# A change to a kernel

A Trainium2 kernel in Tile. Each change is traced through the code before it is run; then its result is given, and at the end why.

## The inputs

From the reference program:

~~~python
D_MODEL = 1024
BATCH = 1
SEQ = 256
DEPTH = 2
N_EVEN = (DEPTH + 1) // 2
N_ODD = DEPTH // 2
D_FF = 2816
N_MOD = 9
EPS = 1e-6
ATT_HEADS = 4
ATT_QK_DIM = 64
ATT_V_DIM = 2 * ATT_QK_DIM
QK_COLS = ATT_HEADS * 2 * ATT_QK_DIM
ATT_WIDTH = ATT_HEADS * ATT_V_DIM
Q_BLOCK = 128
POOL_WINDOWS = (2, 4, 8, 16)
POOL_GROUPS = len(POOL_WINDOWS)
POOL_WIDTH = D_MODEL // 2
POOL_GROUP_DIM = POOL_WIDTH // POOL_GROUPS
AB_IN_WIDTH = 2 * QK_COLS + ATT_WIDTH + POOL_WIDTH
MIX_WIDTH = ATT_WIDTH + POOL_WIDTH
CONV_WIDTH = D_MODEL
CONV_K = 3
kernel_name = "hybrid_diffattn_pool_shortconv_macaron_adaln"
_drawn_inputs = setup_inputs
def setup_inputs(seed: int = 0) -> dict:
    key = jax.random.key(seed)
    ks = jax.random.split(key, 24)
    f32 = jnp.float32
    def nrm(k, shape, scale):
        return jax.random.normal(k, shape, f32) * scale
    D = D_MODEL
    return {
        "x": nrm(ks[0], (BATCH, SEQ, D), 1.0),
        "c": nrm(ks[1], (BATCH, D), 1.0),
        "norm_g": 1.0 + nrm(ks[2], (DEPTH, 3, D), 0.05),
        "w_ada": nrm(ks[3], (DEPTH, D, N_MOD * D), D ** -0.5),
        "b_ada": nrm(ks[4], (DEPTH, N_MOD * D), 0.02),
        "ffn_wg": nrm(ks[5], (DEPTH, 2, D, D_FF), D ** -0.5),
        "ffn_wu": nrm(ks[6], (DEPTH, 2, D, D_FF), D ** -0.5),
        "ffn_wd": nrm(ks[7], (DEPTH, 2, D_FF, D), D_FF ** -0.5),
        "w_in_ab": nrm(ks[8], (N_EVEN, D, AB_IN_WIDTH), D ** -0.5),
        "qk_norm_g": 1.0 + nrm(ks[9], (N_EVEN, 2, ATT_QK_DIM), 0.05),
        "lambda_q1": nrm(ks[10], (N_EVEN, ATT_QK_DIM), 0.1),
        "lambda_k1": nrm(ks[11], (N_EVEN, ATT_QK_DIM), 0.1),
        "lambda_q2": nrm(ks[12], (N_EVEN, ATT_QK_DIM), 0.1),
        "lambda_k2": nrm(ks[13], (N_EVEN, ATT_QK_DIM), 0.1),
        "subln_g": 1.0 + nrm(ks[14], (N_EVEN, ATT_V_DIM), 0.05),
        "pool_w": nrm(ks[15], (N_EVEN, POOL_GROUPS, POOL_GROUP_DIM, POOL_GROUP_DIM), POOL_GROUP_DIM ** -0.5),
        "pool_scale": 1.0 + nrm(ks[16], (N_EVEN, POOL_WIDTH), 0.1),
        "w_out_ab": nrm(ks[17], (N_EVEN, MIX_WIDTH, D), MIX_WIDTH ** -0.5),
        "w_in_c": nrm(ks[18], (N_ODD, D, 3 * CONV_WIDTH), D ** -0.5),
        "conv_w": nrm(ks[19], (N_ODD, CONV_K, CONV_WIDTH), CONV_K ** -0.5),
        "w_out_c": nrm(ks[20], (N_ODD, CONV_WIDTH, D), CONV_WIDTH ** -0.5),
    }
def setup_inputs(seed=0):
    import zlib
    import numpy as np
    out = dict(_drawn_inputs(seed))
    spreads = {}
    factors = {'qk_norm_g': 4.14, 'lambda_q1': 8.0, 'lambda_q2': 3.016, 'subln_g': 2.844}
    for name, (base, spread) in spreads.items():
        noise = np.random.default_rng([zlib.crc32(name.encode()), seed]).standard_normal(out[name].shape)
        drawn = base * np.exp(spread * noise) if base else spread * noise
        out[name] = __import__('jax').numpy.asarray(drawn.astype(out[name].dtype))
    for name, factor in factors.items():
        out[name] = (out[name] * factor).astype(out[name].dtype)
    return out
~~~

## The kernel

This version passes the check below. Parts that the changes do not touch are left out, as marked.

~~~python
import math
from contextlib import ExitStack
import concourse.bass as bass
import concourse.tile as tile
from concourse import mybir
from concourse.masks import make_identity
from concourse._compat import with_exitstack
F32 = mybir.dt.float32
F32R = mybir.dt.float32r
BF16 = mybir.dt.bfloat16
I32 = mybir.dt.int32
AF = mybir.ActivationFunctionType
ALU = mybir.AluOpType
AX = mybir.AxisListType
PSUM = bass.MemoryType.PSUM
ENG = mybir.EngineType
P = 128
D = 1024
T = 256
TX = T + 2
KT = D // P
# ... lines 22 to 30 left out
UBUF = 5
HBUF = 6
POOL_EVERY = 4
RAW_UNITS = 7
WARM = 3
NEG = -1.0e30
ADAB, RAWB = 4, 4
RATE, LATENCY = 0.36e6, 2.0
COST, COST_MM, BURST = 0.6, 0.109, 1.5
LANDED = 8.0
ODELAY = (3, 1)
DTICK = 1.0
# ... lines 43 to 48 stand in the diff
        self.pe, self.raw, self.post, self.lo, self.ticks, self.enter = pe, raw, post, lo, ticks, enter
        self.cost = (COST if raw is None else 24 * COST_MM) if cost is None else cost * COST_MM
        self.away, self.keep, self.hold, self.w = None, keep, 0.0, None
@with_exitstack
def trunk(ctx: ExitStack, tc: tile.TileContext, x, c, norm_g, w_ada, b_ada, ffn_wg, ffn_wu, ffn_wd,
          w_in_ab, qk_norm_g, lambda_q1, lambda_k1, lambda_q2, lambda_k2, subln_g, pool_w,
          pool_scale, w_out_ab, w_in_c, conv_w, w_out_c, out):
    nc = tc.nc
    const = ctx.enter_context(tc.tile_pool(name="const", bufs=1))
    rawp = ctx.enter_context(tc.tile_pool(name="rawp", bufs=RAWB))
    unitp = ctx.enter_context(tc.tile_pool(name="unitp", bufs=UBUF))
    hp = ctx.enter_context(tc.tile_pool(name="hp", bufs=1))
    scr = ctx.enter_context(tc.tile_pool(name="scr", bufs=2))
    adap = ctx.enter_context(tc.tile_pool(name="adap", bufs=ADAB))
    ps_u = ctx.enter_context(tc.tile_pool(name="ps_u", bufs=3, space=PSUM))
    ps_m = ctx.enter_context(tc.tile_pool(name="ps_m", bufs=1, space=PSUM))
    ps_a = ctx.enter_context(tc.tile_pool(name="ps_a", bufs=4, space=PSUM))
    ctx.enter_context(tc.manual_schedule(engines={ENG.PE, ENG.DVE, ENG.Activation, ENG.Pool, ENG.SP}))
    count = [0]
    def nm(s):
        count[0] += 1
        return f"{s}_{count[0]}"
    def banks2(tag):
        return [bank(ps_a, "acc") for _ in range(2)]
    def bank(pool, tag):
        if tag == "misc":
            pay()
        return pool.tile([P, 512], F32, name=nm(tag), tag=tag)
    stack = [None]
    def phase(name):
        if stack[0] is not None:
            stack[0].__exit__(None, None, None)
        stack[0] = tc.tile_pool(name=nm(name), bufs=1, reuse_waits="tile")
        return stack[0].__enter__()
# ... lines 83 to 89 stand in the diff
    nc.scalar.activation(out=cact, in_=c_sb, func=AF.Silu)
    ident = const.tile([P, P], F32, name="ident")
    make_identity(nc, ident)
    fold = const.tile([P, 64], F32, name="fold")
    nc.vector.tensor_tensor(out=fold, in0=ident[:, 0:64], in1=ident[:, 64:P], op=ALU.add)
    ones = const.tile([P, P], F32, name="ones")
    nc.gpsimd.memset(ones, 1.0)
    params = const.tile([P, 2 * P], F32, name="params")
    nb = NMOD * KT
    NOFF = nb
    BOFF = (0, P)
    COFF, PSOFF, SBOFF, QOFF = P + nb, P + nb + 24, P + nb + 28, P + nb + 29
# ... lines 102 to 107 left out
    def ada_reduce(pt, raw, h, n=P):
        nc.vector.tensor_reduce(out=raw[:, 4 * h:4 * h + 4], in_=pt[:, 0:4 * n].rearrange("p (t k) -> p t k", t=4),
                                axis=AX.X, op=ALU.add)
    def ada_turn(acc, pt, m=None):
        m = ident if m is None else m
        n = m.shape[1]
        for t in range(4):
            nc.tensor.matmul(pt[:, t * n:(t + 1) * n], lhsT=acc[:, t * P:(t + 1) * P], rhs=m, start=True, stop=True,
                             is_transpose=n == P, skip_group_check=True)
    def ada_done(layer, i, raw):
        m = const.tile([P, KT], F32, name=nm("mod"))
        b0 = BOFF[layer] + i * KT
        nc.vector.tensor_tensor(out=m, in0=raw, in1=params[:, b0:b0 + KT], op=ALU.add)
        mods[(layer, i)] = m
    def ada_mac(acc, w, k):
        if k == 0:
            nc.vector.tensor_scalar(out=acc, in0=w, scalar1=cact[:, 0:1], scalar2=None, op0=ALU.mult)
        else:
# ... lines 126 to 149 stand in the diff
        landed[0] = max(landed[0], clock[0]) + words * P * 4 / RATE
        return landed[0] + LATENCY
    def fetch():
        while pieces and len(fetched) < ADAB:
            layer, i, k = pieces.pop(0)
# ... lines 155 to 173 stand in the diff
        pay()
    need = [0]
    def schedule(upto, rate):
        def go():
            need[0] = upto
            pace[:] = rate
        return go
    def scale_vec(layer, j):
        v = const.tile([P, KT], F32, name=nm("gsc"))
        g0 = NOFF + (layer * 3 + j) * KT
        nc.vector.scalar_tensor_tensor(out=v, in0=mods[(layer, 3 * j + 1)], scalar=1.0,
# ... lines 185 to 192 left out
    def load_raw(src, nk, ncol):
        t = rawp.tile([P, SLOT], F32, name=nm("raw"), tag="raw")
# ... lines 195 to 197 left out
    class Load:
        def __init__(self, src, nk, ncol):
            self.args, self.v = (src, nk, ncol), None
        def get(self):
            if self.v is None:
# ... lines 203 to 212 left out
    def mm(ps, w, xs, start, stop, ks=None):
        wh, wl = w
        ks = range(len(xs)) if ks is None else ks
# ... lines 216 to 223 left out
    def split_act(pool, src, tag):
        hi = pool.tile([P, T], F32R, name=nm("ah"), tag=f"{tag}h")
        lo = pool.tile([P, T], F32R, name=nm("al"), tag=f"{tag}l")
        nc.scalar.copy(hi, src)
        def low():
            nc.vector.tensor_tensor(out=lo, in0=src, in1=hi.bitcast(F32), op=ALU.subtract)
        return (hi, lo), low
    steps, splits, lead_loads = [], [], []
    done = [0, 0, 0]
    def add(step):
        steps.append(step)
        return step
# ... lines 236 to 241 left out
    def home(s):
        if s.away is not None and HBUF:
            return s.away["pool"], "dw", HBUF
        return unitp, "w", UBUF
    def split_high(until):
        while done[0] < len(splits) and splits[done[0]].at + splits[done[0]].hold <= until:
            s = splits[done[0]]
            pool, tag, bufs = home(s)
            if live.get(tag, 0) >= bufs:
                break
            live[tag] = live.get(tag, 0) + 1
            r = s.raw()
            size = math.prod(r.shape[1:])
            hi = pool.tile([P, 1024 if s.away is None else size], F32R, name=nm("wh"), tag=tag + "h", bufs=bufs)
            nc.scalar.copy(shaped(hi, r), r)
            s.w = (r, hi)
            done[0] += 1
    def split_low(until, pool_until):
        while done[1] < done[0]:
            s = splits[done[1]]
            pool = (done[1] + 1) % POOL_EVERY == 0 if s.lo is None else s.lo == "pool"
            if s.at + s.hold > (pool_until if pool else until):
                break
            r, hi = s.w
            mem, tag, bufs = home(s)
            size = math.prod(r.shape[1:])
            lo = mem.tile([P, 1024 if s.away is None else size], F32R, name=nm("wl"), tag=tag + "l", bufs=bufs)
            done[1] += 1
            eng = nc.gpsimd if pool else nc.vector
            eng.tensor_tensor(out=shaped(lo, r), in0=r, in1=shaped(hi, r).bitcast(F32), op=ALU.subtract)
            s.w = [v[:, 0:size].rearrange("p (a b) -> p a b", a=r.shape[1]) for v in (hi, lo)]
    def plan():
        t = 0.0
        for s in steps:
            s.at = t
            t += s.cost
            if s.raw is not None:
                splits.append(s)
    def run():
        later, order, left, freed = {}, [], {}, {}
        for s in steps:
            if s.raw is not None:
                if s.raw.load not in left:
                    order.append(s.raw.load)
                    left[s.raw.load] = 0
                left[s.raw.load] += 1
        ahead = [0, 0]
        def loads():
            for d in splits[ahead[1]:done[1]]:
                left[d.raw.load] -= 1
            ahead[1] = done[1]
            while ahead[0] < len(order) and (ahead[0] < RAWB or left[order[ahead[0] - RAWB]] == 0):
                order[ahead[0]].get()
                ahead[0] += 1
        for i, s in enumerate(steps):
            clock[0] = s.at
            if s.enter is not None:
                s.enter()
            pay()
            split_high(s.at + LEAD[0])
            split_low(s.at + LEAD[1], s.at + LEAD[2])
            loads()
            for f in later.pop(i, ()):
                f()
            s.pe(s.w) if s.raw is not None else s.pe()
            if s.raw is not None:
                freed.setdefault(i + s.keep, []).append(home(s)[1])
            s.w = None
            for tag in freed.pop(i, ()):
# ... lines 311 to 318 stand in the diff
    def rsqrt(v, w, pool):
        s = scr.tile([P, 16], I32, name=nm("rs_s"), tag="rs_t")[:, 0:w]
        y = scr.tile([P, 16], F32, name=nm("rs_y"), tag="rs_y")[:, 0:w]
        t = scr.tile([P, 16], F32, name=nm("rs_t"), tag="rs_t")[:, 0:w]
        eng = nc.gpsimd if pool else nc.vector
        nc.vector.tensor_scalar(out=s, in0=v.bitcast(I32), scalar1=1, scalar2=None, op0=ALU.logical_shift_right)
        eng.tensor_scalar(out=y.bitcast(I32), in0=s, scalar1=-1.0, scalar2=float(0x5F3759DF),
                          op0=ALU.mult, op1=ALU.add)
        eng.tensor_scalar(out=v, in0=v, scalar1=-0.5, scalar2=None, op0=ALU.mult)
        for _ in range(3):
            eng.tensor_tensor(out=t, in0=y, in1=y, op=ALU.mult)
            eng.tensor_tensor(out=t, in0=t, in1=v, op=ALU.mult)
# ... lines 331 to 336 left out
    def mean_rsqrt(src, w, n, pool=False):
        v = scr.tile([P, 16], F32, name=nm("var"), tag="var")[:, 0:w]
        if pool:
            nc.scalar.activation(out=v, in_=src, func=AF.Identity, scale=1.0 / n, bias=eps)
# ... lines 341 to 343 left out
    class Norm:
# ... lines 345 to 351 left out
        def prepare(self, d):
            if self.gsc is None:
                self.vectors()
            hi = hp.tile([P, TX], F32R, name=nm("xh"), tag=f"g{d}h")
            lo = hp.tile([P, TX], F32R, name=nm("xl"), tag=f"g{d}l")
            s2 = self.sh[:, d:d + 1].to_broadcast([P, 2])
            nc.scalar.copy(hi[:, T:TX], s2)
            nc.vector.tensor_tensor(out=lo[:, T:TX], in0=s2, in1=hi[:, T:TX].bitcast(F32), op=ALU.subtract)
            self.xs[d] = (hi, lo)
        def square(self, d):
            if self.s is None:
                self.s = scr.tile([P, T], F32, name=nm("ssum"), tag="ssum", bufs=1)
# ... lines 364 to 368 left out
        def take(self, d):
            g = self.gsc[:, d:d + 1]
            hi, lo = self.xs[d]
            q = self.square(d)
            nc.scalar.activation(out=hi[:, 0:T], in_=xt[d], func=AF.Copy, scale=g)
            def rest():
                if q is not None:
                    nc.vector.tensor_tensor(out=self.s, in0=self.s, in1=q, op=ALU.add)
                nc.vector.scalar_tensor_tensor(out=lo[:, 0:T], in0=xt[d], scalar=g,
                                               in1=hi[:, 0:T].bitcast(F32), op0=ALU.mult, op1=ALU.subtract)
            return rest
        def total(self):
            self.pr = bank(ps_m, "misc")
# ... lines 382 to 384 left out
        def chain(self):
            y = mean_rsqrt(self.pr[:, 0:2], 2, D, self.start)
# ... lines 387 to 392 left out
        def spread(self):
            self.pb = bank(ps_m, "misc")
# ... lines 395 to 403 left out
        def tile(self, t, a=None, eng=None):
            a = self.scaled(t) if a is None else a
            g, s = self.gsc[:, t:t + 1], self.sh[:, t:t + 1]
            hi = hp.tile([P, T], F32R, name=nm("ah"), tag=f"h{t}h")
            lo = hp.tile([P, T], F32R, name=nm("al"), tag=f"h{t}l")
            h = scr.tile([P, T], F32, name=nm("nh"), tag="nh")
            (eng or nc.gpsimd).tensor_scalar(out=h, in0=a, scalar1=g, scalar2=s, op0=ALU.mult, op1=ALU.add)
            nc.scalar.activation(out=hi, in_=a, func=AF.Identity, scale=g, bias=s)
            self.hs[t] = (hi, lo)
            def low():
                nc.vector.tensor_tensor(out=lo, in0=h, in1=hi.bitcast(F32), op=ALU.subtract)
            return low
        def tiles(self, ts):
            return [(1, f) for f in [self.tile(t) for t in ts]]
        def raw_steps(self, raws, evac, ticks=0.0):
# ... lines 419 to 424 left out
            def new(i):
# ... lines 426 to 429 left out
                else:
                    st[i] = bank(ps_u, "pu")[:, 0:TX]
            def pe(i):
                def f(w):
                    new(i)
                    if i == 0:
                        st["w0"] = w
                        mm(st[0], w, self.xs, True, False, range(6))
                    elif i == 1:
                        mm(st[1], w, self.xs, True, False, range(6))
                        mm(st[0], st["w0"], self.xs, False, True, range(6, KT))
                        mm(st[1], w, self.xs, False, True, range(6, KT))
                        self.total()
                    elif i == 3:
                        mm(st[3], w, self.xs, True, False, range(4))
                        self.spread()
                        mm(st[3], w, self.xs, False, True, range(4, KT))
                    else:
                        mm(st[i], w, self.xs, True, True)
                return f
            def post(i):
                def f():
                    if i == 1:
                        self.chain()
                    if i < 3:
                        return ()
                    late = []
                    if i == 3:
                        self.keep()
                        late += [(1, f) for f in self.held]
                        for j in range(3):
                            late += value(j)
                    late += value(i)
                    t = 2 * (i - 3)
                    if t < KT:
                        late += self.tiles((t, t + 1))
                    return late
# ... lines 467 to 473 stand in the diff
    def finish_tiles(norm, n):
        return list(range(2 * (n - 3), KT))
    def region(accs, d, dn):
        return [accs[e % 4][:, (e // 4) * T:(e // 4 + 1) * T] for e in range(d, d + dn)]
    def down_steps(box, load, acts, first, last=None, dn=1, k0=0, nk=None, lo=None, prepare=(), ticks=0.6):
        out_ = []
        for d in range(0, KT, dn):
            def pick(v, d=d):
                n = v.shape[1] if nk is None else nk
                return v[:, k0:k0 + n, d * P:(d + dn) * P]
            def pe(w, d=d):
                if "accs" not in box:
                    box["accs"] = banks2("acc") + banks2("acc")
                xs = acts()
                for e, r in enumerate(region(box["accs"], d, dn)):
                    we = [a[:, :, e * P:(e + 1) * P] for a in w]
                    mm(r, we, xs, first and d + e < 4, last is not None)
            def post(d=d):
                late = []
                if last is not None:
                    if "gate" not in box:
                        box["gate"] = last[0]()
                    for e, r in enumerate(region(box["accs"], d, dn)):
                        nc.vector.scalar_tensor_tensor(out=xt[d + e], in0=r, scalar=box["gate"][:, d + e:d + e + 1],
                                                       in1=xt[d + e], op0=ALU.mult, op1=ALU.add)
                    for e in range(dn):
                        more = last[1].take(d + e)
                        late += more if isinstance(more, list) else [(TLATE, more)]
                for p in prepare:
                    for e in range(dn):
                        if (d + e) in p[1]:
                            p[0].prepare(p[1][d + e])
                return late
            out_.append(add(Step(pe, raw=Part(load, pick), post=post, lo=lo, ticks=ticks, cost=3 * dn * (load.args[1] if nk is None else nk))))
        return out_
    def ffn(layer, j, norm, target, chunks=CHUNKS, enter=None):
# ... lines 510 to 513 left out
        for n, f0 in zip(chunks, starts):
            cols = slice(f0 * P, (f0 + n) * P)
            loads.append((Load(wg[:, cols], KT, n * P), Load(wu[:, cols], KT, n * P), Load(wd[cols, :], n, D)))
        if norm.start:
            lead_loads.extend([loads[0][0], loads[0][1], loads[1][0], loads[0][2]])
        def piece(ci, which, f):
            return Part(loads[ci][which], lambda v: v[:, :, f * P:(f + 1) * P])
        def gate_out(ci, f, v, bias=None):
            s = box["pool"].tile([P, T], F32, name=nm("sg"), tag=f"sg{f}")
            if bias is None:
# ... lines 524 to 527 left out
        def up_out(ci, f, v, bias=None):
            s = sgs[ci, f]
            if bias is None:
# ... lines 531 to 535 left out
        def plain(ci, which, f, **kw):
            def pe(w):
                box["pu"] = bank(ps_u, "pu")[:, 0:T]
                mm(box["pu"], w, norm.hs, True, True)
            def post():
                more = (gate_out, up_out)[which](ci, f, box["pu"]) or []
                return more
            return add(Step(pe, raw=piece(ci, which, f), post=post, **kw))
        first_step = len(steps)
# ... lines 545 to 560 left out
        for ci, which, f in order:
            n = chunks[ci]
            if which == 2:
                dn = 2 if n < 4 else 1
                get = lambda ci=ci, n=n: [acts[ci, f] for f in range(n)]
                if ci == last:
                    ds = down_steps(box, loads[ci][2], get, False, (lambda: gate_vec(layer, 2 + 6 * j, True), target),
                                    lo="pool", ticks=0)
                    for d in ds:
                        d.away = box
                    ds[0].enter = flush
# ... lines 572 to 575 left out
            if ci == last and which == 1 and isinstance(target, Norm):
                def post(s=s, old=s.post, a=f * KT // n, b=(f + 1) * KT // n):
                    more = old()
                    for d in range(a, b):
                        target.prepare(d)
                    return more
                s.post = post
                s.enter = flush
            if ci == last and which == 1 and f == n - 1:
                s.ticks = 0
        s0 = steps[first_step]
        def go(old=s0.enter):
            if old is not None:
                old()
            box["pool"] = phase("ffn")
            if enter is not None:
                enter()
        s0.enter = go
    def lead(norm, box, piece, gate_out, order):
# ... lines 595 to 600 left out
        def pe1(w):
            st["pu"] = [bank(ps_u, "pu")[:, 0:T] for i in range(n)]
            for k in range(KT):
                for pu, a in zip(st["pu"], (st["w"], w)):
                    mm(pu, a, norm.hs, k == 0, k == KT - 1, [k])
        def post1():
            for (ci, which, f), pu in zip(head, st["pu"]):
                gate_out(ci, f, pu)
        add(Step(pe0, raw=piece(*head[0]), lo="vector", ticks=0, cost=0, keep=1))
        add(Step(pe1, raw=piece(*head[1]), lo="pool", post=post1, ticks=0, cost=48))
    def attention(layer, norm, target, enter=None):
# ... lines 612 to 614 left out
        lqk = [Load(win[4 * h * P:4 * (h + 1) * P, 0:8 * P], 4, D) for h in range(2)]
        lo_p = Load(w_out_ab[0][4 * P:8 * P, :], 4, D)
        lo_o = Load(w_out_ab[0][0:4 * P, :], 4, D)
        B = {}
        mix = [None] * 8
        heads = {}
        def begin():
            ap = B["ap"] = phase("att")
            if enter is not None:
# ... lines 624 to 633 left out
        def small():
# ... lines 635 to 648 left out
            sgv = B["sgv"] = ap.tile([P, 1], F32, name="sgv")
            nc.vector.tensor_scalar(out=sgv, in0=params[:, SBOFF:SBOFF + 1], scalar1=1.0 - LAM_INIT,
# ... lines 651 to 655 left out
        def evac(i, v, b):
            if i < 4:
                nc.scalar.activation(out=B["us"][:, i, :], in_=v, func=AF.Identity, bias=b)
            else:
                vt = B["ap"].tile([P, T], F32, name=nm("vt"), tag="o", bufs=2)
# ... lines 661 to 664 left out
        s0 = len(steps)
        norm.raw_steps(raws, evac)
        def go(old=steps[s0].enter):
            begin()
        steps[s0].enter = go
        def v_transpose():
            B["v"] = B["ap"].tile([P, 2, 512], F32, name="v", tag="v")
            B["pv"] = bank(ps_m, "misc")
# ... lines 673 to 678 left out
        def token_major(banks, w, k0, first, last, shared=False):
            wh, wl = w
            n = wh.shape[1]
            for kk in range(n):
                hi, lo = norm.hs[k0 + kk]
                for i in range(2):
                    ts = slice(i * P, (i + 1) * P)
                    for a, b in ((hi, wh), (hi, wl), (lo, wh)):
                        nc.tensor.matmul(banks[i], lhsT=a[:, ts], rhs=b[:, kk, :],
                                         start=first and kk == 0 and a is hi and b is wh and not (shared and i),
                                         stop=last and kk == n - 1 and a is lo, skip_group_check=True)
        def pool_sums():
# ... lines 691 to 693 left out
            for g in range(4):
                n, sh = 4 - g, 1 << g
                s1 = ap.tile([P, n, T], F32, name=nm("ps"), tag="p" if g % 2 else "v", bufs=2 if g % 2 else 1)
# ... lines 697 to 708 left out
        def pool_out(e):
            def pe():
                B["pp"] = bank(ps_a, "acc") if e else bank(ps_u, "pu")
                for g in range(2):
                    nc.tensor.matmul(B["pp"][:, g * T:(g + 1) * T], lhsT=B["pw"][:, 2 * e + g, :], rhs=B["dv"][2 * e + g],
                                     start=True, stop=True, skip_group_check=True)
            def post():
                lows = []
                for g in range(2 * e, 2 * e + 2):
                    hi = hp.tile([P, T], F32R, name=nm("ah"), tag=f"g{4 + g}h")
                    lo = hp.tile([P, T], F32R, name=nm("al"), tag=f"g{4 + g}l")
                    s, pp = params[:, PSOFF + g:PSOFF + g + 1], B["pp"][:, (g % 2) * T:(g % 2 + 1) * T]
                    nc.scalar.activation(out=hi, in_=pp, func=AF.Copy, scale=s)
                    def low(hi=hi, lo=lo, s=s, pp=pp):
                        nc.vector.scalar_tensor_tensor(out=lo, in0=pp, scalar=s, in1=hi.bitcast(F32),
                                                       op0=ALU.mult, op1=ALU.subtract)
                    mix[4 + g] = (hi, lo)
                    lows.append((1, low))
                return lows
            return Step(pe, post=post, ticks=0)
        def qk_step(e, u, **kw):
# ... lines 730 to 732 left out
            def pe(w):
                if u == 0:
                    B["qk", e] = banks2("qk")
                token_major(B["qk", e], w, 2 * u, u == 0, u == 3)
            def post():
                if u < 3:
                    return ()
                sqs = []
                for i in range(2):
                    sq = B["ap"].tile([P, 512], F32, name=nm("sqq"), tag="sqq", bufs=2)
                    nc.scalar.activation(out=sq, in_=B["qk", e][i], func=AF.Square)
                    sqs.append(sq)
                def late():
                    ss = scr.tile([P, 16], F32, name=nm("ss"), tag="ss")
                    for i in range(2):
                        nc.vector.tensor_reduce(out=ss[:, 8 * i:8 * i + 8],
                                                in_=sqs[i].rearrange("p (a n) -> p a n", n=QK), axis=AX.X, op=ALU.add)
                    y = mean_rsqrt(ss, 16, QK)
                    for i in range(2):
                        qn = B["ap"].tile([P, 512], F32, name=nm("qn"), tag="sqq", bufs=2)
                        nc.vector.tensor_tensor(out=qn.rearrange("p (a n) -> p a n", n=QK),
                                                in0=B["qk", e][i].rearrange("p (a n) -> p a n", n=QK),
                                                in1=y[:, 8 * i:8 * i + 8].unsqueeze(2).to_broadcast([P, 8, QK]),
                                                op=ALU.mult)
                        B["qn", e, i] = qn
                return [(1 + e, late)]
            return Step(pe, raw=Part(lqk[u // 2], pick), post=post, **kw)
        def qk_turn(e, i):
            def pe():
                B["pt"] = bank(ps_u, "pu") if i else bank(ps_m, "misc")
                for b in range(4):
                    nc.tensor.transpose(out=B["pt"][:, b * P:(b + 1) * P], in_=B["qn", e, i][:, b * P:(b + 1) * P],
                                        identity=ident)
            def post():
                if i == 0:
                    B["qkt", e] = B["ap"].tile([P, 4, T], F32, name=nm("qk"), tag=f"qk{e}")
                for s in range(2):
                    nc.scalar.activation(out=B["qkt", e][:, 2 * s:2 * s + 2, i * P:(i + 1) * P],
                                         in_=B["pt"][:, s * T:(s + 1) * T].rearrange("p (b t) -> p b t", b=2),
                                         func=AF.Copy, scale=params[:, QOFF + s:QOFF + s + 1])
            return Step(pe, post=post, ticks=0)
        def scores(hd):
            e, h = hd // 2, hd % 2
            st = {}
            def pe():
                qk = B["qkt", e]
                st["sc"] = [bank(ps_u, "pu") for j in range(2)]
                for j in range(2):
                    rows, sc = slice(j * QK, (j + 1) * QK), st["sc"][j]
                    for i in range(2):
                        c0, n = i * P, (i + 1) * P
                        nc.tensor.matmul(sc[:, c0:c0 + n], lhsT=qk[rows, h, i * P:(i + 1) * P],
                                         rhs=qk[rows, 2 + h, 0:n], start=True, stop=False, skip_group_check=True)
                        nc.tensor.matmul(sc[:, c0 + n - P:c0 + n], lhsT=B["identb"], rhs=B["mask"],
                                         start=False, stop=True, skip_group_check=True)
            def post():
                p = B["ap"].tile([P, 2, 384], F32, name=nm("p"), tag="p", bufs=2)
# ... lines 790 to 792 left out
                for j in range(2):
# ... lines 794 to 797 left out
                    for i in range(2):
                        nc.scalar.activation(out=p[:, j, i * P:i * P + (i + 1) * P],
                                             in_=st["sc"][j][:, i * P:i * P + (i + 1) * P], func=AF.Exp,
                                             scale=sca, bias=mx[:, j, i:i + 1], accum_out=sm[:, j, i:i + 1])
# ... lines 802 to 809 left out
                def weights():
                    w = B["ap"].tile([P, 384], F32, name=nm("w"), tag="w", bufs=4)
# ... lines 812 to 817 left out
            return Step(pe, post=post, ticks=0)
        def w_turn(hd):
            def pe():
                B["pt"] = bank(ps_u, "pu")
                for b in range(3):
                    nc.tensor.transpose(out=B["pt"][:, b * P:(b + 1) * P], in_=heads["w", hd][:, b * P:(b + 1) * P],
                                        identity=ident)
            def post():
                wt = heads["wt", hd] = B["ap"].tile([P, 384], F32, name=nm("wt"), tag="sqq", bufs=2)
                nc.scalar.copy(wt, B["pt"][:, 0:384])
            return Step(pe, post=post, ticks=0)
        def attend(hd):
            def pe():
                po = B["po"] = bank(ps_u, "pu")[:, 0:T]
                wt, v = heads["wt", hd], B["v"]
                hv = slice(hd * P, (hd + 1) * P)
                nc.tensor.matmul(po[:, 0:P], lhsT=wt[:, 0:P], rhs=v[:, 0, hv], start=True, stop=True,
                                 skip_group_check=True)
                nc.tensor.matmul(po[:, P:T], lhsT=wt[:, P:T], rhs=v[:, 0, hv], start=True, stop=False,
                                 skip_group_check=True)
                nc.tensor.matmul(po[:, P:T], lhsT=wt[:, T:384], rhs=v[:, 1, hv], start=False, stop=True,
                                 skip_group_check=True)
            def post():
                e, h = hd // 2, hd % 2
                o = heads["o", hd] = B["ap"].tile([P, T], F32, name=nm("o"), tag="o", bufs=2)
                nc.scalar.copy(o, B["po"])
                if h == 0:
                    heads["ss", e] = scr.tile([P, 4], F32, name=nm("sso"), tag="sso")
                for i in range(2):
                    q = scr.tile([P, T], F32, name=nm("sq"), tag="sq")
                    nc.scalar.activation(out=q[:, 0:P], in_=o[:, i * P:(i + 1) * P], func=AF.Square,
                                         accum_out=heads["ss", e][:, 2 * h + i:2 * h + i + 1])
                if h == 0:
                    return ()
                def late():
                    y = mean_rsqrt(heads["ss", e], 4, P)
                    for g in range(2):
                        on = heads["on", 2 * e + g] = B["ap"].tile([P, T], F32, name=nm("on"), tag=f"dv{g}")
                        for i in range(2):
                            ts = slice(i * P, (i + 1) * P)
                            nc.vector.tensor_scalar(out=on[:, ts], in0=heads["o", 2 * e + g][:, ts],
                                                    scalar1=y[:, 2 * g + i:2 * g + i + 1], scalar2=None, op0=ALU.mult)
                return [(ODELAY[e], late)]
            return Step(pe, post=post, ticks=0)
        def o_turn(e):
            def pe():
                B["pt"] = bank(ps_m, "misc")
                for g in range(2):
                    for i in range(2):
# ... lines 867 to 880 stand in the diff
                return v[:, 4 * u:4 * u + 4, 2 * P:4 * P]
            def pe(w):
                if u == 0:
                    b = bank(ps_a, "acc")
                    B["vb"] = [b[:, 0:T], b[:, T:2 * T]]
                token_major(B["vb"], w, 4 * u, u == 0, u == 1, shared=True)
            def post():
                if u:
                    for i in range(2):
                        nc.scalar.copy(B["v"][:, i, 2 * P:4 * P], B["vb"][i])
            return Step(pe, raw=Part(lv, pick), post=post, ticks=0)
        def left(a, b):
            return lambda: [(1, f) for f in [norm.tile(t) for t in range(a, b)]]
        def chained(step, *fs):
            old = step.post
            def post():
                more = list((old() if old is not None else None) or ())
                for f in fs:
                    more += f() or ()
                return more
            step.post = post
# ... lines 902 to 907 left out
        add(chained(qk_step(0, 0, lo="vector", ticks=0), left(6, 8)))
        add(chained(qk_step(0, 1, lo="vector"), small, quiet(pool_sums)))
        add(qk_step(0, 2, lo="vector"))
        add(qk_step(0, 3, lo="vector"))
        add(qk_step(1, 0, lo="vector"))
        add(qk_step(1, 1, lo="vector"))
        add(qk_step(1, 2, lo="vector"))
        add(qk_turn(0, 0))
        add(qk_turn(0, 1))
        add(qk_step(1, 3, lo="vector"))
        add(scores(0))
        add(v_step(0))
        add(Step(v_transpose, post=quiet(v_copy), ticks=0))
        add(v_step(1))
        add(scores(1))
        add(pool_out(0))
        add(qk_turn(1, 0))
        add(w_turn(0))
        add(qk_turn(1, 1))
        add(pool_out(1))
        add(attend(0))
        box = {}
        k = len(steps)
        down_steps(box, lo_p, lambda: mix[4:8], True, lo="pool", ticks=DTICK)
# ... lines 932 to 938 stand in the diff
        steps[-4].enter = flush
        k = len(steps)
        down_steps(box, lo_o, lambda: mix[2:4], False, (lambda: gate_vec(layer, 5, False), target), dn=2, k0=2, nk=2,
                   lo="pool", ticks=0)
# ... lines 943 to 948 stand in the diff
        B = {}
        keep, ys = {}, [None] * KT
        def part(f0, m):
            ld = Load(win[:, f0 * P:(f0 + m) * P], KT, m * P)
            return [Part(ld, lambda v, f=f: v[:, :, f * P:(f + 1) * P]) for f in range(m)]
        rc, rb, rx = [part(o, 4) + part(o + 4, 4) for o in (KT, 0, 2 * KT)]
        def c_out(t, v, b=None):
            k = B["cp"].tile([P, T], F32, name=nm("kc"), tag=f"k{t}")
            if b is None:
                nc.scalar.copy(k, v)
            else:
                nc.scalar.activation(out=k, in_=v, func=AF.Identity, bias=b)
            keep["c", t] = k
        def plain(raw, out_, **kw):
            def pe(w):
                B["pu"] = bank(ps_u, "pu")[:, 0:T]
                mm(B["pu"], w, norm.hs, True, True)
            return add(Step(pe, raw=raw, post=lambda: out_(B["pu"]), **kw))
        def b_out(t):
            def f(pu):
                k = keep["b", t] = B["cp"].tile([P, T], F32, name=nm("kb"), tag="kb", bufs=2)
                nc.scalar.copy(k, pu)
            return f
        def x_out(t):
            def f(pu):
                v = B["cp"].tile([P, T], F32, name=nm("cv"), tag="cv", bufs=2)
                y = B["cp"].tile([P, T], F32, name=nm("cy"), tag="cy", bufs=2)
                cw = [params[:, COFF + j * KT + t:COFF + j * KT + t + 1] for j in range(3)]
                nc.vector.tensor_tensor(out=v, in0=pu, in1=keep["c", t], op=ALU.mult)
# ... lines 978 to 989 left out
        s0 = len(steps)
        n = RAW_UNITS
        norm.raw_steps(rc[:n], lambda i, v, b: c_out(i, v, b))
        def go():
            B["cp"] = phase("conv")
            if enter is not None:
                enter()
        steps[s0].enter = go
        for t in range(n, KT):
            plain(rc[t], lambda pu, t=t: c_out(t, pu))
        for t in range(KT):
            plain(rb[t], b_out(t))
            plain(rx[t], x_out(t), ticks=0.5)
        box = {}
        lds = [Load(w_out_c[0][4 * h * P:(4 * h + 4) * P, :], 4, D) for h in range(2)]
        ds = down_steps(box, lds[0], lambda: ys[0:4], True, prepare=[(target, {d: d for d in range(KT)})], ticks=0)
        ds[0].enter = flush
        down_steps(box, lds[1], lambda: ys[4:8], False, (lambda: gate_vec(layer, 5, False), target), lo="pool", ticks=0)
    class Out:
        def __init__(self):
            self.ob = None
        def take(self, d):
            if self.ob is None:
                self.ob = [adap.tile([P, D], F32, name=nm("ob"), tag="adaw") for i in range(2)]
            box = {}
            def turn():
                px = box["px"] = bank(ps_u, "pu")
# ... lines 1017 to 1034 left out
    background.extend((9 * layer + i, ada_steps(layer, i)) for layer in range(2) for i in range(9) if layer or i > 1)
# ... lines 1036 to 1039 left out
    def load_ada(k, n):
        t = rawp.tile([P, SLOT], F32, name=nm("raw"), tag="raw")
        v = t[:, 0:4 * D].rearrange("p (k n) -> p k n", k=2)
        for j in range(0, 2, n):
            nc.sync.dma_start(out=v[:, j:j + n, :], in_=view[:, k + j:k + j + n, 0:2 * D])
        wa.extend([v[:, j, 0:D], v[:, j, D:2 * D]] for j in range(2))
    load_ada(0, 2)
    xr = []
    for i in range(2):
        xx = sp.tile([P, D], F32, name=nm("xin"))
# ... lines 1050 to 1063 left out
    for k in (6, 7):
        wa.append([])
        for i in range(2):
            w = adap.tile([P, D], F32, name=nm("adaw"), tag="adaw")
            nc.sync.dma_start(out=w, in_=view[:, k, i * D:(i + 1) * D])
# ... lines 1069 to 1071 left out
    acc = [sp.tile([P, D], F32, name=f"acc0{i}") for i in range(2)]
    raw = [const.tile([P, KT], F32, name=nm("modr")) for i in range(2)]
    norm = norms[0]
    def macs(ks):
        for k in ks:
            for i in (1, 0):
                ada_mac(acc[i], wa[k][i], k)
    qs = []
    for t in range(KT):
        px = bank(ps_u, "pu")
# ... lines 1082 to 1085 left out
        if q is not None:
# ... lines 1087 to 1094 left out
    pp = bank(ps_m, "misc")
# ... lines 1096 to 1103 left out
    pts = {}
    for i in (1, 0):
        pts[i] = banks2("acc")
        for h in range(2):
            seg = slice(h * 512, (h + 1) * 512)
            ada_mac(acc[i][:, seg], wa[KT - 1][i][:, seg], KT - 1)
            ada_turn(acc[i][:, seg], pts[i][h], fold)
    split_high(0.5)
    for i in (1, 0):
        for h in range(2):
            ada_reduce(pts[i][h], raw[i], h, P // 2)
        ada_done(0, i, raw[i])
# ... lines 1116 to 1118 left out
    for t in range(KT):
        low = norm.tile(t, xn[t], nc.gpsimd if t % 2 else nc.vector)
        if lows:
            lows.pop(0)()
        lows.append(low)
    lows.pop(0)()
# ... lines 1125 to 1151 left out
~~~

## The check

Each version is built for the chip and then run in the instruction-level simulator with its race detector on. The run must end, and the outputs must be finite and agree with the reference within bounds. A version can fail by a data race, a semaphore race, a deadlock, NaN or inf, wrong values, a read of memory that it has not written, or a refusal by the build. The simulator fills memory that was never written with NaN and refuses most reads of bytes that still belong to an earlier tile. Tile gives a tile its slot at its first write; tiles of one tag take their slots in the order in which the code first writes them, while other ready work may be reordered; a deadlock over slots is found when the kernel is built.

## Change 1, to the kernel above

~~~diff
--- before.py
+++ after.py
@@ -43,6 +43,9 @@
 HOLD = (0.0, 0.0, 1.0, 1.0, 1.0, 1.0, 1.0)
 LEAD = (12.0, 8.0, 8.0)
 TLATE = 2
+TURN = (3.0, 5.0)
+RLO = ("pool", "pool", "pool", "pool", "vector", "vector", "vector")
+KEEPD, TURNB = 0, 1
 RATES = ((0, 1.0), (0, 1.0), (0, 1.0), (0, 1.0), (0, 1.0), (0, 0.4))
 class Step:
     def __init__(self, pe, raw=None, post=None, lo=None, ticks=1.0, enter=None, cost=None, keep=0):
@@ -83,7 +86,7 @@
     owed, background = [], []
     def pay():
         while owed:
-            owed.pop()()
+            owed.pop(0)()
     c_sb = const.tile([P, KT], F32, name="c_sb")
     nc.sync.dma_start(out=c_sb, in_=c[0].rearrange("(p k) -> p k", k=KT))
     cact = const.tile([P, KT], F32, name="cact")
@@ -126,24 +129,23 @@
             nc.vector.scalar_tensor_tensor(out=acc, in0=w, scalar=cact[:, k:k + 1], in1=acc,
                                            op0=ALU.mult, op1=ALU.add)
     def ada_steps(layer, i):
-        acc = None
+        acc = adap.tile([P, D], F32, name=nm("acc"), tag="acc", bufs=1)
         for k in range(KT):
-            if k == 0:
-                acc = adap.tile([P, D], F32, name=nm("acc"), tag="acc", bufs=1)
             ada_mac(acc, fetched.pop(0)[1], k)
             fetch()
-            yield k + 1 < KT
-        yield False
+            if k + 1 < KT:
+                yield None
         raw = const.tile([P, KT], F32, name=nm("modr"))
+        t = clock[0]
         for h in range(2):
-            pt = bank(ps_m, "misc")
+            yield t + TURN[h]
+            pt = bank(ps_u, "pu") if h and TURNB else bank(ps_m, "misc")
             ada_turn(acc[:, h * 512:(h + 1) * 512], pt)
             def reduce(pt=pt, h=h):
                 ada_reduce(pt, raw, h)
                 if h:
                     ada_done(layer, i, raw)
             owed.append(reduce)
-            yield h == 1
     clock, landed = [0.0], [0.0]
     fetched, pieces = [], [(layer, i, k) for layer in range(2) for i in range(NMOD) if layer or i > 1 for k in range(KT)]
     def transfer(words):
@@ -155,19 +157,20 @@
             w = adap.tile([P, D], F32, name=nm("adaw"), tag="adaw")
             nc.sync.dma_start(out=w, in_=w_ada[layer].rearrange("(p k) n -> p k n", k=KT)[:, k, i * D:(i + 1) * D])
             fetched.append((transfer(D), w))
-    pace, mac = [0.0, 0.0], [True]
+    pace, due = [0.0, 0.0], [None]
     def advance():
-        n = next(background[0][1], None)
-        if n is None:
+        try:
+            due[0] = next(background[0][1])
+        except StopIteration:
             background.pop(0)
-        else:
-            mac[0] = n
-        return n is not None
+            due[0] = None
     def tick(n):
         pace[0] = min(pace[0] + pace[1] * n, BURST)
-        while background and pace[0] >= 1.0 and not (mac[0] and fetched and fetched[0][0] > clock[0]):
-            if advance():
-                pace[0] -= 1.0
+        if background and due[0] is not None and due[0] <= clock[0]:
+            advance()
+        while n and background and due[0] is None and pace[0] >= 1.0 and fetched[0][0] <= clock[0]:
+            advance()
+            pace[0] -= 1.0
     def flush():
         while background and background[0][0] <= need[0]:
             advance()
@@ -311,8 +314,8 @@
                 live[tag] -= 1
             for delay, f in s.post() or () if s.post is not None else ():
                 later.setdefault(i + delay, []).append(f)
-            if s.ticks:
-                tick(s.ticks)
+            clock[0] += s.cost
+            tick(s.ticks)
         for i in sorted(later):
             for f in later[i]:
                 f()
@@ -467,7 +470,7 @@
                 return f
             self.held = []
             for i, raw in enumerate(raws):
-                add(Step(pe(i), raw=raw, post=post(i), lo=("pool", "vector", "pool", "vector", "pool")[i] if i < 5 else "vector",
+                add(Step(pe(i), raw=raw, post=post(i), lo=RLO[i],
                          ticks=ticks, keep=int(i == 0), cost=(18, 30)[i] if i < 2 else 24))
                 steps[-1].hold = HOLD[i]
             return st
@@ -867,14 +870,16 @@
                         nc.tensor.transpose(out=B["pt"][:, g * T + i * P:g * T + (i + 1) * P],
                                             in_=heads["on", 2 * e + g][:, i * P:(i + 1) * P], identity=ident)
             def post():
+                pts = [B["pt"][:, g * T:(g + 1) * T] for g in range(2)]
                 for g in range(2):
                     hi = hp.tile([P, T], F32R, name=nm("ah"), tag=f"h{2 * e + g}h")
+                    nc.scalar.activation(out=hi, in_=pts[g], func=AF.Copy, scale=B["sgv"])
+                    mix[2 * e + g] = [hi, None]
+                for g in range(2):
                     lo = hp.tile([P, T], F32R, name=nm("al"), tag=f"h{2 * e + g}l")
-                    pt = B["pt"][:, g * T:(g + 1) * T]
-                    nc.scalar.activation(out=hi, in_=pt, func=AF.Copy, scale=B["sgv"])
-                    nc.vector.scalar_tensor_tensor(out=lo, in0=pt, scalar=B["sgv"], in1=hi.bitcast(F32),
+                    nc.vector.scalar_tensor_tensor(out=lo, in0=pts[g], scalar=B["sgv"], in1=mix[2 * e + g][0].bitcast(F32),
                                                    op0=ALU.mult, op1=ALU.subtract)
-                    mix[2 * e + g] = (hi, lo)
+                    mix[2 * e + g][1] = lo
             return Step(pe, post=post, ticks=0)
         def v_step(u):
             def pick(v):
@@ -932,7 +937,7 @@
         ds = steps[k:]
         del steps[k:]
         order = [ds[0], w_turn(1), scores(2), attend(1), ds[1], scores(3), ds[2], ds[3], w_turn(2), ds[4], attend(2),
-                 o_turn(0), ds[5], w_turn(3), ds[6], attend(3), ds[7]]
+                 o_turn(0), ds[5], w_turn(3)] + ([ds[6]] if KEEPD < 2 else []) + [attend(3)] + ([ds[7]] if KEEPD < 1 else [])
         steps.extend(order)
         down_steps(box, lo_o, lambda: mix[0:2], False, dn=2, k0=0, nk=2, lo="pool",
                    prepare=[(target, {d: d for d in range(KT)})], ticks=0)
@@ -943,6 +948,7 @@
         last2 = steps[k:]
         del steps[k:]
         steps.append(o_turn(1))
+        steps.extend(ds[8 - KEEPD:])
         steps.extend(last2)
     def conv(layer, norm, target, enter=None):
         win = w_in_c[0]
~~~

### Trace

1. The hunks, in order.
 - Constants: `TURN`, `RLO` (7 entries), `KEEPD, TURNB = 0, 1`.
 - `pay`: the `owed` list is taken from the front instead of the back.
 - `ada_steps`: `acc` (tag "acc", bufs=1) is named before the loop. The generator yields None between macs and a due time before each turn. The second turn moves from "misc" (ps_m, 1 bank) to "pu" (ps_u, 3 banks).
 - `advance`/`tick`: the `mac` flag becomes `due`. A due turn can be emitted after any step.
 - `run`: `clock[0] += s.cost`, and `tick` is called even with zero ticks.
 - `raw_steps`: the engine for the low split comes from `RLO[i]`.
 - `o_turn`: both ScalarE writes come first, then both VectorE writes. `mix` entries become lists.
 - Attention order: `ds[6]`, `ds[7]` are conditional, and `ds[8 - KEEPD:]` is appended.

2. Constants. `RLO[i]` needs i ≤ 6. `steps[-1].hold = HOLD[i]` already indexes a 7-entry tuple with the same i, and the conv passes `rc[:n]` with n = 7, so i ends at 6. No index error.

3. `pay` order. Can two reductions now be owed at once? Yes: in `flush`, the h=0 turn appends reduce(0), then h=1 takes "pu", where `bank` does not pay, and appends reduce(1). Reduce(1) also calls `ada_done`, which reads all eight columns of `raw`. With `owed.pop(0)()` reduce(0) writes columns 0:4 first, then reduce(1) writes 4:8, and only then is `raw` read. From the back, columns 0:4 would have been unwritten at that read. The changed line closes this.

4. `ada_steps` by hand.
 - Trip 1: `acc` is only named, and its slot comes with `ada_mac(acc, ..., 0)`, the `tensor_scalar`. `fetch()` refills, then `yield None`.
 - Trip 4, k=3: it accumulates and yields None.
 - Trip 8, k=7: it accumulates with no yield, names `raw`, sets t = clock, and yields t+3.
 - Next trip: "misc", four transposes, reduce(0) owed, yield t+5.
 - Last trip: "pu", four transposes, reduce(1) owed, then StopIteration. `background.pop(0)` runs and due becomes None.

 Could the next item overwrite `acc` before the second turn? Its first mac needs `background[0]` to be the next item, so the pop has happened and all eight transposes of the old `acc` are already emitted. The one slot waits only on earlier PE work.

5. `tick` by hand. A paced mac happens only when `due[0] is None`. Due is None either between macs or at the start of an item, and in both cases the generator's next act is `fetched.pop(0)`. Can `fetched[0]` be an empty list? `pieces` holds 16 items of 8 and `background` holds the same 16 items, so a fetched tile remains for each unperformed mac as long as the first `fetch()` came earlier. That call is in left-out lines; the old loop with an empty list also reached `fetched.pop(0)`, so it had the same need. Zero-tick steps stop at `while n`. Burst 1.5 allows one mac per tick.

6. Clock. `plan` sets `s.at` as the running sum of costs, so `clock[0] += s.cost` equals the next step's `s.at`. With raw cost 24·0.109 = 2.6, a turn due at t+3 comes about two steps later and t+5 shortly after. `cost` is numeric for every Step, 0 included.

7. Turns in zero-tick steps: can "misc" still have an unemitted reader? `run` calls `tick` after `s.post()`. `qk_turn` and `o_turn` emit their reads of `B["pt"]` in post, and `chain` reads `pr` in the post of raw step 1. What reads `pb` is in left-out lines. The risk would be a held reader queued on VectorE behind the owed reduction.

 That needs a due turn inside raw steps with zero ticks. Before the conv's or attention's raw steps come only zero-tick downs: after an ffn, eight outputs of 1.3 µs per dn=1 step, over 10 µs in all, plus the zero-tick last up step (2.6 µs). After attention there are four steps of 1.3, an `o_turn` of 0.6 and four more of 1.3. Both due times (3 and 5 µs after the last mac) expire there. The ffn's own raw ticks are left out.

8. The "pu" slot. Could the new h=1 bank meet three held banks?
 - `scores` takes two and reads them in post. `attend`, `w_turn`, `plain` and `qk_turn` take one and read it in post.
 - `pool_out(0)` leaves `low` reading `pp` one step later, so one bank is held and two remain.
 - In `raw_steps`, units 0 to 2 wait for post 3 while unit 3 is also allocated. Four tiles cannot sit in three "pu" banks, so some use another pool in the left-out branch. By step 7 no turn is carried into the attention and conv raw steps.
 - In the down steps `region` uses only "acc" banks.

 So each new wait for a "pu" bank is on readers already emitted, or on at most one late reader with other banks free.

9. The bank itself. `pt` is [128, 512] fp32, one whole bank. Transposes write fp32 blocks 0:128 up to 384:512. The Trainium skill says a `first_mm` clears bits only in its own 2 KiB bank, so a separate "pu" bank disturbs no open sum in "acc". VectorE may read PSUM, so `ada_reduce` is legal there.

10. `flush`. It ignores due times and drains every item ≤ `need[0]`, then calls `pay()`. With two items, the second's "misc" call pays both reductions of the first before its transposes, so the single bank's reader is emitted first. `mods` for every needed index therefore exists when `flush` returns. A due time left over can belong only to a later item, since the pop sets None.

11. `RLO`. Raw units 1 and 3 move from VectorE to GpSimd, and unit 4 moves to VectorE. `r`, `hi` and `lo` are all SBUF, so GpSimd's lack of PSUM access does not matter. `done[1]` still advances one at a time, and `live` limits "w" to 5 before a high is made, so each low slot's earlier PE reader is already emitted.

12. `o_turn`. `pts` is taken in post while `B["pt"]` is this step's bank. For g=0,1 the ScalarE writes fill `mix[2e+g] = [hi, None]`; then each `lo` is computed from `mix[2*e + g][0]` and stored in `[1]`. Does any consumer see None? The consumers call `acts()` inside `pe`, in steps after this post. ScalarE and VectorE reading halves of one PSUM bank could collide, as the skill warns, but within one tile Tile orders the two engines.

13. Attention order with `KEEPD = 0`: `[ds[6]]`, `attend(3)` and `[ds[7]]` remain, and `ds[8:]` is empty. The sequence is unchanged, and `steps[-4].enter = flush` is set before that tail.

14. Weighing. No certain fault appears. The riskiest new access is the h=1 transpose into "pu" after a zero-tick step. It closes because post has emitted the readers of those banks, and because `owed.pop(0)()` keeps reduce(0) ahead of `ada_done`. What remains uncertain is the unseen bank choice and ticks in the ffn's raw steps, where a slot cycle would be a deadlock. The forecast is a pass.

Verdict before the run: it passes the check (chance of passing: 84 in 100).

### Result

The version passed the check.

## Why change 1 passed

A near version read memory that it had not written, or went out of bounds:

~~~text
RuntimeError: Attempt to read data for sbuf tensor modr_715_3864 (id: 634) accessed memory that's partially uninitialized
~~~

From that version to this one:

~~~diff
--- before.py
+++ after.py
@@ -45,5 +45,5 @@
 TLATE = 2
 TURN = (3.0, 5.0)
-RLO = ("pool", "pool", "vector", "vector", "pool", "vector", "vector")
+RLO = ("pool", "pool", "pool", "pool", "vector", "vector", "vector")
 KEEPD, TURNB = 0, 1
 RATES = ((0, 1.0), (0, 1.0), (0, 1.0), (0, 1.0), (0, 1.0), (0, 0.4))
@@ -87,5 +87,5 @@
     def pay():
         while owed:
-            owed.pop()()
+            owed.pop(0)()
     c_sb = const.tile([P, KT], F32, name="c_sb")
     nc.sync.dma_start(out=c_sb, in_=c[0].rearrange("(p k) -> p k", k=KT))
~~~

The place most open to failure is the pair of reductions of one modulation vector. With `TURNB = 1` the second turn takes its bank from `ps_u` under the tag "pu". `bank` calls `pay()` only for "misc", so `flush`, which advances without a `pay()` between the two turns, can leave both reductions in `owed`.

The second one also runs `ada_done`, which reads all eight columns of `raw`, while each `ada_reduce` writes only `raw[:, 4 * h:4 * h + 4]`. `owed.pop(0)()` runs h=0 first, so columns 0:4 are written before `ada_done` reads them.

The near version has `owed.pop()()`. It runs h=1 first: columns 4:8 are written, then `ada_done` reads columns 0:4, still unwritten. The message names `modr_715_3864` as "partially uninitialized", and "modr" is the name given to `raw`, which fits this half-written state. The `RLO` hunk only moves low splits between engines and does not touch `raw`.

Before the change both turns used "misc", so the second `bank` call paid the first reduction and at most one was owed at a time. The deciding rule comes from the code's emission order; the message confirms it.

On a chip. No chip run of this version is shown, and a pass in the simulator leaves that open.

The trace in hindsight. Step 3 decided it: it followed two owed reductions through `flush` and named the read of columns 0:4 that last-in order would make too early; the near run shows that failure.

Step 7's eight dn=1 steps are right for a last chunk of four tiles: each costs 12 × 0.109 = 1.3 µs, about 10.5 in all. It rests on `CHUNKS`, which is not printed; a last chunk of two tiles would halve it.

Steps 5, 7 and 8 left the first `fetch()`, the reader of `pb` and the fourth raw bank to unprinted lines. The pass settles that no slot cycle or empty `fetched` stopped this build and run.

To carry over. When deferred work of one buffer moves to a pool whose allocation no longer drains the queue, check the order in which the queue is emptied, since a last-in order can run the final reader before an earlier part is written.
